# A change to a kernel

A Trainium2 kernel in raw Bass. Each change is traced through the code before it is run; then its result is given, and at the end why.

## The inputs

From the reference program:

~~~python
D_MODEL = 1024
BATCH = 1
SEQ = 512
DEPTH = 1
CTX_LEN = 256
GRID_W = 64
ROPE_THETA = 10000.0
NORM_EPS = 1e-6
Q_BLOCK = 128
A_HEADS = 4
A_HEAD_DIM = 64
A_WIDTH = A_HEADS * 2 * A_HEAD_DIM
B_HEADS = 8
B_NOPE = 64
B_ROPE = 32
B_VDIM = 64
B_Q_RANK = 256
B_KV_RANK = 128
B_WIDTH = B_HEADS * B_VDIM
MIX_WIDTH = A_WIDTH + B_WIDTH
IN_WIDTH = 3 * A_WIDTH + B_Q_RANK + B_KV_RANK + B_ROPE
SPLIT_POINTS = (A_WIDTH, 2 * A_WIDTH, 3 * A_WIDTH, 3 * A_WIDTH + B_Q_RANK,
                3 * A_WIDTH + B_Q_RANK + B_KV_RANK)
FFN_HIDDEN = -(-8 * D_MODEL // (3 * 256)) * 256
DEPTH_2 = 2
HEAD_DIM = 64
A_HEADS_2 = 8
A_KV_HEADS = 2
NB_KH_MAX = 8
NB_KW = 16
C_HEADS = 16
C_KV_HEADS = 2
C_WINDOW = 128
D_FF = 2816
CONV_W = 3
LN_EPS = 1e-5
RMS_EPS = 1e-6
NEG = -1e30
DN_ALPHA = (2 * DEPTH_2) ** 0.25
DN_BETA = (8 * DEPTH_2) ** -0.25
N_EVEN = (DEPTH_2 + 1) // 2
N_ODD = DEPTH_2 // 2
A_Q = A_HEADS_2 * HEAD_DIM
A_KV = A_KV_HEADS * HEAD_DIM
B_W = B_HEADS * HEAD_DIM
def setup_inputs(seed=0):
    out = dict(first_inputs(seed))
    for name, value in second_inputs(seed + 1).items():
        if name != "x":
            out[name + "_2"] = value
    return out
def setup_inputs(seed=0):
    import zlib
    import numpy as np
    out = dict(_drawn_inputs(seed))
    spreads = {}
    factors = {'b_ada': 4.52,
     'q_a_norm': 8.0,
     'kv_a_norm': 8.0,
     'w_q_up': 2.722,
     'diff_lambda': 4.334,
     'diff_subln': 6.333,
     'ctx_2': 5.414,
     'ada_b_2': 5.933,
     'ev_q_gain_2': 8.0,
     'ev_k_gain_2': 8.0,
     'ev_rpb_2': 8.0,
     'od_sink_2': 8.0,
     'ffn_conv_b_2': 8.0}
    for name, (base, spread) in spreads.items():
        noise = np.random.default_rng([zlib.crc32(name.encode()), seed]).standard_normal(out[name].shape)
        drawn = base * np.exp(spread * noise) if base else spread * noise
        out[name] = __import__('jax').numpy.asarray(drawn.astype(out[name].dtype))
    for name, factor in factors.items():
        out[name] = (out[name] * factor).astype(out[name].dtype)
    return out
~~~

## The kernel

This version passes the check below. Parts that the changes do not touch are left out, as marked.

~~~python
import math
from contextlib import ExitStack
import numpy as np
import concourse.bass as bass
from concourse import mybir
F32 = mybir.dt.float32
F32R = mybir.dt.float32r
ALU = mybir.AluOpType
ACT = mybir.ActivationFunctionType
AX = mybir.AxisListType
P = 128
D = 1024
# ... lines 13 to 18 left out
LAT, CTX, ALL = (2, 3, 4, 5), (0, 1), (0, 1, 2, 3, 4, 5)
# ... lines 20 to 41 left out
        self.sem, self.unit, self.n, self.at, self.counting = sem, unit, 0, {}, True
    def up(self, key=0):
        self.n += self.unit
        self.at[key] = self.n
        return self.sem, self.unit
# ... lines 47 to 77 left out
class Kit:
    def __init__(self, nc, t, out, ctx):
        self.t, self.out = t, out
        def sb(name, n, dt=F32, st=ctx):
            return st.enter_context(nc.sbuf_tensor(name, [P, n], dt))
# ... lines 83 to 87 left out
        for L in (1, 2):
# ... lines 89 to 91 left out
        self.ACC = sb("ACC", 2048)
# ... lines 93 to 98 left out
        self.CS = sb("CS", 32)
        self.SM = sb("SM", 256)
        self.NLT = sb("NLT", 4)
        self.PS = ctx.enter_context(nc.psum_tensor("PS", [P, 8, 512], F32))
        self.att, self.split_att, self.ff = [], [], []
        for L in range(3):
# ... lines 105 to 156 left out
        self.dv_row = sig("dv_row")
# ... lines 158 to 161 left out
        self.dv_mod = sig("dv_mod")
# ... lines 163 to 217 left out
        self.ident, self.ones = self.con("ident"), self.con("ones")
        self.bank = {}
    def cols(self, name, i=0, n=None):
        a, b = CC[name]
        return self.COLS[:, a + i:(a + i + n) if n else b]
# ... lines 223 to 228 left out
    def mod(self, layer, vec, which):
        i = (layer * 8 + vec * 4 + which) * 8
        return self.MOD[:, i:i + 8]
    def ps(self, key):
        return self.PS[:, self.bank.get(key, 0), :]
# ... lines 234 to 236 left out
    def part(self, j, u):
        if j:
            return self.reg(0, 7168 + 2048 * u, 9216 + 2048 * u, 2)
        return self.ring(0, u + 1, 2, 1024)
# ... lines 241 to 267 left out
    def reg(self, L, a, b, c=None):
# ... lines 269 to 285 left out
    def halves(self, L):
        F, out = self.ff[L], []
        for part in ("HH", "HL"):
            out.append([(F[part] if gi == 0 else F[part + "c"])[:, 0:8 * len(tts) * P].rearrange("p (c t) -> p c t", c=8)
# ... lines 290 to 325 left out
    def scores(self, name, n):
        b = 2 * (n % 2) if name == "B" else self.ring_bank(n)
        return self.PS[:, b:b + 2, :].rearrange("p b n -> p (b n)")
    def turned_banks(self, name):
        return 4 if name == "B" else 6
    def result(self, name, q):
        return self.ps(("out", name, q))[:, 0:P] if name == "B" else self.PS[:, self.result_bank(name, q), 384:512]
# ... lines 333 to 343 left out
PROJ = [
    [("k", 512, 512, ALL), ("b", 1792, 160, CTX), ("b", 1536, 416, LAT), ("q", 0, 512, LAT), ("v", 1024, 512, ALL)],
    [("kva", 512, 256, ALL), ("qa", 0, 512, ALL), ("kb", 1280, 512, ALL), ("qb", 768, 512, ALL), ("vb", 1792, 512, ALL)],
    [("kva", 1024, 256, LAT + CTX), ("q2", 0, 512, LAT), ("q2", 512, 512, LAT)],
# ... lines 348 to 355 left out
WOUT_TT = [LAT, LAT + CTX, LAT]
CHUNKS = [WIDE, NARROW, WIDE]
PLAN = [ffn_plan(c) for c in CHUNKS]
GROUPS = [[(0, LAT)], [(0, LAT), (1, CTX)], [(0, LAT)]]
# ... lines 360 to 384 left out
def sync_program(k, e, w):
# ... lines 386 to 452 left out
    for j in range(2):
        for u in range(4):
            if (j, u) == (1, 3):
                first(0)
            e.dma_start(k.part(j, u), wk(t["w_ada"], 2 * u, 2, 1024 * j, 1024)).then_inc(*k.part_in[4 * j + u].up())
# ... lines 458 to 468 left out
    for L in (1, 2):
# ... lines 470 to 479 left out
def tensor_program(k, e, w):
    PS, ident, ones = k.PS, k.ident, k.ones
    rot = {"set": list(range(8)), "n": 0}
    freed = [[] for _ in range(8)]
    def take(key):
        b = rot["set"][rot["n"] % len(rot["set"])]
        rot["n"] += 1
        k.bank[key] = b
        for s in freed[b]:
            w.wait_ge(*s)
        return b
    def ada(first, last):
        for i in range(first, last):
# ... lines 493 to 495 left out
            for v in vecs(i):
                a = k.ACC[:, v * 1024:(v + 1) * 1024]
                w.wait_ge(*k.con_in())
                if j in (2, 5):
                    for h in range(2):
                        b = take(("ada", i, v, h))
                        w.wait_ge(*k.dv_ada((i, 7, v)))
                        m = e.matmul(PS[:, b, :], ones, a[:, h * 512:(h + 1) * 512], start=True, stop=True)
                        m.then_inc(*k.pe_ada.up((i, v, h) if h == 0 else (i, v)))
                        freed[b] = [k.dv_g((i, v, h))]
                else:
                    b = take(("ada", i, v))
                    w.wait_ge(*k.dv_ada((i, 7, v)))
                    for c in range(8):
                        m = e.matmul(PS[:, b, c:c + 1], a[:, c * P:(c + 1) * P], ones[:, 0:1], start=True, stop=True)
                    m.then_inc(*k.pe_ada.up((i, v)))
                    freed[b] = [k.dv_mod((layer, v, j))]
# ... lines 513 to 516 left out
    def turn_x(L, vec, tts, cs=range(8)):
        w.wait_ge(*k.con_in())
        for c in cs:
            b = take(("xt", L, vec, c))
            for i, tt in enumerate(tts):
                w.wait_ge(*k.x_ready(L, tt))
                m = e.transpose(PS[:, b, i * P:(i + 1) * P], k.x(tt)[:, c * P:(c + 1) * P], ident)
            m.then_inc(*k.pe_xt.up((L, vec, c)))
            freed[b] = [k.dv_ht((L, vec, c)) if c % 2 else k.ac_ht((L, vec, c))]
# ... lines 526 to 537 left out
    def turn(L, u, kind, tt):
        base = scratch(L, u)
        if kind == "b":
            if tt >= 2:
                w.wait_ge(*k.ac_plain((L, u, "cq")))
                b = take(("cq", u))
                for i in range(2):
                    m = e.transpose(PS[:, b, i * P:(i + 1) * P], k.X[:, base + i * P:base + (i + 1) * P], ident)
                m.then_inc(*k.pe_turn.up(("cq", u)))
                freed[b] = [k.dv_turned(("cq", u))]
            w.wait_ge(*k.ac_plain((L, u, "ckv")))
            b = take(("turn", L, u))
            e.transpose(PS[:, b, 0:P], k.X[:, base + 512:base + 640], ident).then_inc(*k.pe_turn.up((L, u)))
            freed[b] = [k.dv_turned((L, u))]
            return
        w.wait_ge(*tile_done(k, L, u, kind, tt))
        b = take(("turn", L, u))
        for i in range(1 if kind == "kva" else 4):
            m = e.transpose(PS[:, b, i * P:(i + 1) * P], k.X[:, base + i * P:base + (i + 1) * P], ident)
        m.then_inc(*k.pe_turn.up((L, u)))
        freed[b] = [k.dv_turned((L, u)) if turned_by_dve(L, u) else k.ac_turned((L, u))]
    def project(L):
        have, late = set(), []
        hh, hl = k.ht(L)
        for pi, (kind, c0, n, tts) in enumerate(PROJ[L]):
            parts = [[x.rearrange("p (a b) -> p a b", a=4) for x in k.weights(L, h, n)] for h in range(2)]
            pairs = unit_pairs(L, pi)
            for pair in pairs:
# ... lines 566 to 572 stand in the diff
                    for b, (u, _, _, tt) in zip(bs, pair):
                        s = slice(tt * P, (tt + 1) * P)
                        for i in range(4):
                            c = 4 * h + i
                            w.wait_ge(*k.dv_plo((L, pi, h, i // 2)))
                            w.wait_ge(*k.ac_hth((L, vec, c)))
                            e.matmul(PS[:, b, 0:n], hh[:, c, s], wh[:, i, :], start=c == 0, stop=False)
                            e.matmul(PS[:, b, 0:n], hh[:, c, s], wl[:, i, :], start=False, stop=False)
                            w.wait_ge(*k.dv_htl((L, vec, c)))
                            m = e.matmul(PS[:, b, 0:n], hl[:, c, s], wh[:, i, :], start=False, stop=c == 7)
                        if h == 1:
                            m.then_inc(*k.pe_proj.up((L, u)))
                            freed[b] = bank_after(L, u, kind, tt)
                    if h == 0:
                        if pair is pairs[-1]:
                            m.then_inc(*k.pe_half.up((L, pi)))
# ... lines 589 to 601 left out
    class Att:
        def __init__(self, name, n_pt):
            self.name, self.n_pt, self.n, self.outs = name, n_pt, 0, 0
            for b in range(6):
                for s in freed[b]:
# ... lines 607 to 617 left out
        def turn(self, i, at, ready):
            T = PS[:, 4:6, :].rearrange("p b n -> p (b n)")
            Pt = k.att[0]["HT"][:, at * 768:(at + 1) * 768]
            for h, a in enumerate((0, 4)):
# ... lines 622 to 625 left out
                for c in range(a, min(6, a + 4)):
                    m = e.transpose(T[:, c * P:(c + 1) * P], Pt[:, c * P:(c + 1) * P], ident)
                m.then_inc(*k.pe_pt.up((self.name, i, h)))
                self.item[("turned", h)] = i
        def out_pair(self, p, n_p, vs):
# ... lines 631 to 633 left out
            for s in freed[b]:
# ... lines 635 to 638 left out
            for c in range(6):
                for j in range(2):
                    o = (n_p + (2 * p + j) % self.n_pt) * 768 + c * P
                    m = e.matmul(PS[64 * j:64 * j + 64, b, 0:P], vs[j](c), k.att[0]["HT"][:, o:o + P],
                                 start=c == 0, stop=c == 5)
            m.then_inc(*k.pe_out.up((self.name, p)))
            freed[b] = [k.ac_out((self.name, p))]
        def close(self):
            for b in range(4):
                freed[b] = [k.ac_exp((self.name, self.n - 1))]
            freed[4] = [k.ac_ptc((self.name, self.item[("turned", 0)]))]
            freed[5] = [k.dv_ptc((self.name, self.item[("turned", 1)]))]
    class PairAtt:
        def __init__(self, name, L, n_p, n_pt):
            self.name, self.n_p, self.n_pt, self.HT = name, n_p, n_pt, k.att[L]["HT"]
        def free(self, b):
            for s in freed[b]:
                w.wait_ge(*s)
        def score_pair(self, p, mms):
# ... lines 658 to 665 left out
            for n in (2 * p, 2 * p + 1):
                for b in range(2):
                    freed[k.ring_bank(n) + b] = [k.ac_exp((self.name, n))]
        def turn(self, i, at, nkt, ready):
            T = PS[:, 6:8, :].rearrange("p b n -> p (b n)")
            Pt = self.HT[:, at * 768:at * 768 + nkt * P]
            for h, a in enumerate(range(0, nkt, 4)):
                w.wait_ge(*ready)
                self.free(6 + h)
                for c in range(a, min(nkt, a + 4)):
                    m = e.transpose(T[:, c * P:(c + 1) * P], Pt[:, c * P:(c + 1) * P], ident)
                m.then_inc(*k.pe_pt.up((self.name, i, h)))
                freed[6 + h] = [k.dv_ptc((self.name, i)) if h else k.ac_ptc((self.name, i))]
# ... lines 679 to 685 left out
        def out_one(self, i, v):
# ... lines 687 to 692 left out
            freed[b] = [k.ac_out((self.name, i))]
        def out_pair(self, p, vs, nkt):
# ... lines 695 to 703 left out
            freed[b] = [k.ac_out((self.name, p))]
# ... lines 705 to 742 left out
    def w_out(L, bg):
        for x in (k.dv_end, k.ac_end, k.pl_end):
            w.wait_ge(*x(("att", L)))
        for i, n in out_order(L):
            tt = WOUT_TT[L][i]
            xh, xl = k.out_parts(L, i)
            b = take(("wo", L, tt, n))
            for c in range(8):
                wh, wl = k.out_weights(L, n, c // 4)
                x = slice(c * P, (c + 1) * P)
                w.wait_ge(*k.ac_xh((L, tt, c // 4)))
                w.wait_ge(*k.dv_wolo((L, n, c // 4, c % 4 // 2)))
                e.matmul(PS[:, b, :], xh[:, x], wh[:, c % 4, :], start=c == 0, stop=False)
                e.matmul(PS[:, b, :], xh[:, x], wl[:, c % 4, :], start=False, stop=False)
                w.wait_ge(*(k.pl_xl if L == 1 else k.dv_xl)((L, tt, c // 4)))
                m = e.matmul(PS[:, b, :], xl[:, x], wh[:, c % 4, :], start=False, stop=c == 7)
            m.then_inc(*k.pe_wout.up((L, tt) if n else (L, tt, 0)))
            freed[b] = [k.dv_yg(("wo", L, tt, n))]
            if n:
                step(bg, 3 if L == 0 else (3, 1, 1, 1, 0, 0)[i])
    def ffn(L, bg):
        F, plan, chunks, groups = k.ff[L], PLAN[L], CHUNKS[L], GROUPS[L]
        HH, HL = k.halves(L)
        for gi, (vec, tts) in enumerate(groups):
            for c in range(8):
                b = take(("fx", L, gi, c))
                for i, tt in enumerate(tts):
                    w.wait_ge(*k.mid_ready(L, tt))
                    m = e.transpose(PS[:, b, i * P:(i + 1) * P], k.x(tt)[:, c * P:(c + 1) * P], ident)
                m.then_inc(*k.pe_xt.up(("f", L, gi, c)))
                freed[b] = [k.dv_y(("fx", L, gi, c)) if c % 2 else k.ac_y(("fx", L, gi, c))]
        def up(pi, gi, wh, wl):
            T = len(groups[gi][1]) * P
            def three(b, j, c, first, last):
                h_, l_ = wh[:, c, j * P:(j + 1) * P], wl[:, c, j * P:(j + 1) * P]
                e.matmul(PS[:, b, 0:T], h_, HH[gi][:, c, :], start=first, stop=False)
                e.matmul(PS[:, b, 0:T], h_, HL[gi][:, c, :], start=False, stop=False)
                return e.matmul(PS[:, b, 0:T], l_, HH[gi][:, c, :], start=False, stop=last)
            if pi == 0:
                bs = [take(("up", L, pi, gi, j)) for j in range(2)]
                for c in range(8):
                    w.wait_ge(*k.dv_lo(("fx", L, gi, c)))
                    w.wait_ge(*k.dv_wlo((L, pi, c // 4)))
                    for j in range(2):
                        m = three(bs[j], j, c, c == 0, c == 7)
                        if c == 7:
                            m.then_inc(*k.pe_up.up((L, pi, gi, j)))
            else:
                bs = []
                for j in range(2):
                    bs.append(take(("up", L, pi, gi, j)))
                    for c in range(8):
                        w.wait_ge(*k.dv_wlo((L, pi, c // 4)))
                        m = three(bs[j], j, c, c == 0, c == 7)
                    m.then_inc(*k.pe_up.up((L, pi, gi, j)))
            if L == 0:
                freed[bs[0]], freed[bs[1]] = [k.ac_y((L, pi, gi))], [k.dv_y((L, pi, gi))]
            else:
                freed[bs[0]], freed[bs[1]] = [k.dv_y((L, pi, gi, 0))], [k.dv_y((L, pi, gi, 1))]
        def down(pi, gi, tt, b, c, n, us):
# ... lines 803 to 805 left out
            s = slice((tt - groups[gi][1][0]) * P, (tt - groups[gi][1][0] + 1) * P)
            for i in range(n):
# ... lines 808 to 810 left out
                e.matmul(PS[:, b, :], ah, wh[:, i, :], start=first, stop=False)
                e.matmul(PS[:, b, :], ah, wl[:, i, :], start=False, stop=False)
                m = e.matmul(PS[:, b, :], al, wh[:, i, :], start=False, stop=last)
            return m
        ups = [pi for pi, q in enumerate(plan) if q[0] == "up"]
        for pi, q in enumerate(plan):
# ... lines 817 to 825 left out
            if g < len(chunks) - 1:
                if c == 0:
                    bs = {tt: take(("down", L, g, h, tt)) for _, tts in groups for tt in tts}
                for gi, (vec, tts) in enumerate(groups):
                    for tt in tts:
                        m = down(pi, gi, tt, bs[tt], c, n, us)
                        if c + n == len(us):
                            m.then_inc(*k.pe_down.up((L, g, h, tt)))
                            freed[bs[tt]] = [k.dv_yg((L, g, h, tt))]
                        elif (gi, tt) == (len(groups) - 1, tts[-1]):
                            m.then_inc(*k.pe_down.up((L, pi)))
            elif h == 1:
                for gi, (vec, tts) in enumerate(groups):
                    for tt in tts:
                        for hh in range(2):
                            b = take(("down", L, g, hh, tt))
                            m = down(pi - 1 + hh, gi, tt, b, 0, n, us)
                            m.then_inc(*k.pe_down.up((L, g, hh, tt)))
                            freed[b] = [k.dv_yg((L, g, hh, tt))]
            step(bg, 2)
        step(bg, 100)
    def rows(j):
        w.wait_ge(*k.ac_cs())
# ... lines 849 to 875 stand in the diff
    rows(1)
    columns(1)
    project(0)
    scores_ready(0)
    rot["set"], rot["n"] = [6, 7], 0
    bg = ada(1, 4)
    a = PairAtt("A", 0, 6, 2)
    QT, KT, V = k.reg(0, 0, 2048, 4), k.reg(0, 2048, 5120, 4), k.reg(0, 5120, 8192, 6)
    for i in range(16):
        h, tt = i // 4, LAT[i % 4]
        a.score_pair(i, [full_mm(QT[64 * s:64 * s + 64, h, (tt - 2) * P:(tt - 1) * P], KT[64 * s:64 * s + 64, h, :])
                         for s in range(2)])
        if i >= 3:
            a.out_one(i - 3, lambda c, h=(i - 3) // 4: V[:, c, h * P:(h + 1) * P])
        if i >= 2:
# ... lines 891 to 897 left out
    rot["set"], rot["n"] = list(range(8)), 0
    CQT, CKVT, _ = k.latents()
    todo = []
    def turn_up(g, i, kind):
# ... lines 902 to 904 left out
        b = take(("turn", "up", n))
        o = (n % 3) * 640
        for h in range(4):
            m = e.transpose(PS[0:96, b, h * P:(h + 1) * P], k.X[:, o + 96 * h:o + 96 * h + 96], ident)
        m.then_inc(*k.pe_turn.up(("up", n)))
        freed[b] = [k.dv_turned(("up", n)) if n % 2 else k.ac_turned(("up", n))]
    def turn_cat(tt):
        w.wait_ge(*k.dv_sub(("cat", tt)))
        b = take(("cat", tt))
        for i in range(4):
            m = e.transpose(PS[:, b, i * P:(i + 1) * P], k.x(tt)[:, i * P:(i + 1) * P], ident)
        m.then_inc(*k.pe_turn.up(("cat", tt)))
        freed[b] = [k.ac_cat(tt)]
    w.wait_ge(*k.dv_turned((0, 11)))
    for g in range(2):
        wq, wkv = k.ring(0, 2 + 2 * g, 2, 384), k.ring(0, 3 + 2 * g, 1, 512)
        for i in range(10):
            n = 10 * g + i
            tt = LAT[i] if i < 4 else ALL[i - 4]
            if i < 4:
                w.wait_ge(*k.ring_in[2 + 2 * g](("qup", g)))
                b = take(("proj", "up", n))
                for c in range(2):
                    m = e.matmul(PS[:, b, 0:384], CQT[:, c, (tt - 2) * P:(tt - 1) * P], wq[:, c, :], start=c == 0, stop=c == 1)
                m.then_inc(*k.pe_proj.up(("qup", g, tt)))
            else:
                w.wait_ge(*k.ring_in[3 + 2 * g](("kvup", g)))
                b = take(("proj", "up", n))
                e.matmul(PS[:, b, :], CKVT[:, tt * P:(tt + 1) * P], wkv[:, 0, :], start=True,
                         stop=True).then_inc(*k.pe_proj.up(("kvup", g, tt)))
            freed[b] = [k.ac_plain(("up", n))]
            if n == 0:
                for x in LAT:
# ... lines 938 to 944 left out
    rot["set"], rot["n"] = [6, 7], 0
# ... lines 946 to 950 left out
    for g in range(2):
        QB, KB, VB = b_views(k, g)
        for hp in range(2):
            for tt in LAT:
# ... lines 955 to 958 left out
    rot["set"], rot["n"] = list(range(8)), 0
# ... lines 960 to 965 left out
    for L in (1, 2):
        project(L)
        rot["set"], rot["n"] = [6, 7], 0
# ... lines 969 to 972 left out
        rot["set"], rot["n"] = list(range(8)), 0
# ... lines 974 to 987 left out
def scratch_free(k, L, u):
    spilled = [k.spilled[tt](L) for tt in (ALL if L == 1 else LAT)] if L else []
    if L == 0:
# ... lines 991 to 994 left out
        return [k.pe_turn((0, u - 4))] + ([k.pl_kr((0, u - 4))] if UNITS[0][u - 4][2:] in [("b", tt) for tt in LAT] else [])
# ... lines 996 to 1018 left out
def turned_to(k, L, u):
    _, pi, kind, tt = UNITS[L][u]
    at, lat = slice(tt * P, (tt + 1) * P), slice((tt - 2) * P, (tt - 1) * P)
# ... lines 1022 to 1039 left out
def layer1_items(k):
# ... lines 1041 to 1043 left out
    for part in range(2):
        for hp in range(4):
            for tt in ALL:
                mm, vs = [], []
                for h in ((hp, hp + 4) if part == 0 else (2 * hp, 2 * hp + 1)):
                    s, c = (h // 4, h % 4) if part == 0 else (h % 2, h // 2)
                    q = (QA if part == 0 else QB)[64 * s:64 * s + 64, c, tt * P:(tt + 1) * P]
                    kt = KA[64 * s:64 * s + 64, :] if part == 0 else KB[64 * s:64 * s + 64, c, :]
                    mm.append([(0, 512, q, kt[:, 0:512]), (512, 256, q, kt[:, 512:768])] if tt >= 2 else
                              [(0, 256, q, kt[:, 0:256])])
                    if part == 0:
# ... lines 1055 to 1058 left out
                out.append({"mm": mm, "v": vs, "nk": nk, "nkt": nk // P, "tt": tt, "col": 4 * part + hp,
                            "bias": [2 * hp, 2 * hp + 1] if part and tt >= 2 else None})
    return out
def layer2_items(k):
    QA, KA, VA = k.reg(2, 0, 4096, 8), k.reg(2, 4096, 4864), k.reg(2, 4864, 5632, 6)
    out = []
    for hp in range(8):
        for tt in LAT:
# ... lines 1067 to 1080 left out
def layer0_items(k):
    out = []
    for g in range(2):
        QB, KB, VB = b_views(k, g)
        for hp in range(2):
            for tt in LAT:
# ... lines 1087 to 1119 left out
def vector_program(k, e, w):
    PS, X = k.PS, k.X
    def ada(first, last):
        for i in range(first, last):
            layer, j, _ = ADA[i]
            for c in range(8):
                raw = k.ADAW[:, c % 2 * 1024:(c % 2 + 1) * 1024]
                for v in vecs(i):
                    a, col = k.ACC[:, v * 1024:(v + 1) * 1024], (16 if layer else 0) + v * 8 + c
                    w.wait_ge(*k.ada_landed(i, c))
                    w.wait_ge(*k.ac_cs())
                    if c == 0:
                        if ada_before(i, v) is not None:
                            w.wait_ge(*k.pe_ada((ada_before(i, v), v)))
                        e.tensor_scalar(a, raw, k.CS[:, col:col + 1], None, ALU.mult).then_inc(*k.dv_ada.up((i, c, v)))
                    else:
                        w.wait_ge(*k.dv_ada((i, c - 1, v)))
                        e.scalar_tensor_tensor(out=a, in0=raw, scalar=k.CS[:, col:col + 1], in1=a, op0=ALU.mult,
                                               op1=ALU.add).then_inc(*k.dv_ada.up((i, c, v)))
# ... lines 1139 to 1141 left out
            for v in vecs(i):
                if j in (2, 5):
                    w.wait_ge(*k.gate_in[2 * v + (j == 5)](layer))
                    for h in range(2):
                        g = k.gate(v, j)[:, h * 512:(h + 1) * 512]
                        w.wait_ge(*k.pe_ada((i, v, 0) if h == 0 else (i, v)))
                        e.tensor_tensor(g, g, k.ps(("ada", i, v, h)), ALU.add).then_inc(*k.dv_g.up((i, v, h)))
                else:
                    w.wait_ge(*k.pe_ada((i, v)))
                    e.scalar_tensor_tensor(out=k.mod(layer, v, {0: 0, 1: 1, 3: 2, 4: 3}[j]), in0=k.ps(("ada", i, v))[:, 0:8],
                                           scalar=1.0 if j in (1, 4) else 0.0, in1=k.cols("ba", layer * 48 + j * 8, 8),
                                           op0=ALU.add, op1=ALU.add).then_inc(*k.dv_mod.up((layer, v, j)))
# ... lines 1154 to 1157 left out
    def variance(key, ss, a, inv, eps):
        e.tensor_scalar(a, ss, inv, eps, ALU.mult, ALU.add).then_inc(*k.dv_var.up(key))
# ... lines 1160 to 1162 left out
    def turn_x(L, vec, tts):
        off, n = tts[0] * P, len(tts) * P
        sh, sc = k.mod(L, vec, 0), k.mod(L, vec, 1)
        hh, hl = k.ht(L)
        def low(c):
            w.wait_ge(*k.ac_hth((L, vec, c)))
            e.tensor_tensor(hl[:, c, off:off + n], k.turn_place(L, c, n), hh[:, c, off:off + n].bitcast(F32),
                            ALU.subtract).then_inc(*k.dv_htl.up((L, vec, c)))
        for c in range(8):
            if c % 2:
                w.wait_ge(*k.pe_xt((L, vec, c)))
                w.wait_ge(*k.dv_mod((L, vec, 0)))
                w.wait_ge(*k.dv_mod((L, vec, 1)))
                if c >= 4:
                    w.wait_ge(*k.dv_htl((L, vec, c - 4)))
                elif vec != int(L != 2):
                    w.wait_ge(*k.dv_htl((L, 1 - vec, c + 4)))
                e.tensor_scalar(k.turn_place(L, c, n), k.ps(("xt", L, vec, c))[:, 0:n], sc[:, c:c + 1], sh[:, c:c + 1],
                                ALU.mult, ALU.add).then_inc(*k.dv_ht.up((L, vec, c)))
            if c >= 2:
                low(c - 2)
        low(6)
        low(7)
# ... lines 1186 to 1205 left out
    def head_norm(L, u, src, n, gain, base, width, dst, perm):
# ... lines 1207 to 1210 left out
        e.tensor_reduce(ss, heads(sq, n), AX.X, ALU.add).then_inc(*k.dv_sum.up(key))
# ... lines 1212 to 1245 left out
        ps, base = k.ps(("proj", L, u)), scratch(L, u)
# ... lines 1247 to 1293 left out
    def project(L):
# ... lines 1295 to 1299 left out
        for pi in range(len(PROJ[L])):
            pairs = unit_pairs(L, pi)
            for pair in pairs:
                vec = int(pair[0][3] < 2)
                if vec not in have:
                    have.add(vec)
                    turn_x(L, vec, CTX if vec else LAT)
# ... lines 1307 to 1321 left out
    def lowest(s, table, start, out):
        return e.tensor_tensor_reduce(out=s, in0=s, in1=table, scale=-1.0, scalar=start, op0=ALU.add, op1=ALU.min, accum_out=out)
# ... lines 1324 to 1331 left out
    def mix(i):
# ... lines 1333 to 1341 left out
        e.scalar_tensor_tensor(out=pa, in0=pb, scalar=rho, in1=pa, op0=ALU.mult, op1=ALU.add).then_inc(*k.dv_p.up(("A", i)))
    def pt_tail(name, L, n, nkt, n_p, n_pt):
# ... lines 1344 to 1349 left out
        e.tensor_copy(k.att[L]["HT"][:, o + 512:o + nkt * P], PS[:, k.turned_banks(name) + 1, 0:nkt * P - 512]).then_inc(*k.dv_ptc.up((name, n)))
    def out_weights_low(L, n, h, i):
        hi, lo = k.out_weights(L, n, h)
        x = slice(2 * i, 2 * i + 2)
# ... lines 1354 to 1404 left out
    def layer_norm(stage, L, tt, ready):
# ... lines 1406 to 1424 left out
        if tt == last_tile(L):
            w.wait_ge(*k.dv_sub(key))
            w.wait_ge(*k.lg_in[1]((stage, L)))
            e.tensor_tensor(x, x, lg[:, 1024:2048], ALU.add).then_inc(*k.dv_ln.up(key))
# ... lines 1429 to 1440 left out
    def w_out(L, bg):
# ... lines 1442 to 1447 left out
        def low(i):
            xh, xl = k.out_parts(L, i)
            tt = WOUT_TT[L][i]
            for h in range(2):
                x = slice(h * 512, h * 512 + 512)
# ... lines 1453 to 1463 left out
        for i, tt in enumerate(WOUT_TT[L]):
            for n in range(2):
# ... lines 1466 to 1474 left out
                if L:
# ... lines 1476 to 1478 left out
                    e.scalar_tensor_tensor(out=k.x(tt)[:, n * 512:(n + 1) * 512], in0=old, scalar=ALPHA, in1=y, op0=ALU.mult,
                                           op1=ALU.add).then_inc(*k.dv_x.up(("wo", L, tt, n)))
# ... lines 1481 to 1487 left out
    def ffn(L, bg):
# ... lines 1489 to 1492 left out
        at = {x: i for i, x in enumerate(order)}
        def split_up(pi):
# ... lines 1495 to 1499 left out
            for i, x in enumerate((slice(0, half), slice(half, a * b))):
                w.wait_ge(*k.ac_whi((L, pi, i)))
                e.tensor_tensor(lo[:, x], raw[:, x], hi[:, x].bitcast(F32), ALU.subtract).then_inc(*k.dv_wlo.up((L, pi, i)))
        def residual(g, h, tt):
# ... lines 1504 to 1520 left out
            if L > 0 and g == 0:
                e.scalar_tensor_tensor(out=xs, in0=xs, scalar=ALPHA, in1=y, op0=ALU.mult,
                                       op1=ALU.add).then_inc(*k.dv_x.up((L, g, h, tt)))
            else:
                w.wait_ge(*x_added(k, L, g - 1, h, tt))
                e.tensor_tensor(xs, xs, y, ALU.add).then_inc(*k.dv_x.up((L, g, h, tt)))
# ... lines 1527 to 1536 left out
        for gi, (vec, tts) in enumerate(groups):
            T = len(tts) * P
            sh, sc = k.mod(L, vec, 2), k.mod(L, vec, 3)
# ... lines 1540 to 1546 left out
            for c in range(8):
                if c % 2:
                    y = F["TMP"][:, c % 4 * 512:c % 4 * 512 + T]
                    w.wait_ge(*k.pe_xt(("f", L, gi, c)))
                    w.wait_ge(*k.dv_mod((L, vec, 3)))
                    w.wait_ge(*k.dv_mod((L, vec, 4)))
# ... lines 1553 to 1556 left out
                    e.tensor_scalar(y, k.ps(("fx", L, gi, c))[:, 0:T], sc[:, c:c + 1], sh[:, c:c + 1], ALU.mult,
                                    ALU.add).then_inc(*k.dv_y.up(("fx", L, gi, c)))
# ... lines 1559 to 1563 left out
        for pi, q in enumerate(plan):
# ... lines 1565 to 1569 left out
            if q[0] == "up":
                i = ups.index(pi)
                for gi, (vec, tts) in enumerate(groups):
                    T = len(tts) * P
                    ps = [k.ps(("up", L, pi, gi, j)) for j in range(2)]
# ... lines 1575 to 1580 left out
                    else:
                        z = y[1]
                        for j in range(2):
                            ch = (L - 1) * 132 + j * 22 + q[2]
                            w.wait_ge(*k.ac_y((L, pi, gi, j)))
                            e.scalar_tensor_tensor(out=y[j][:, 1:T], in0=ps[j][:, 0:T - 1], scalar=k.cols("cw", ch, 1),
                                                   in1=y[j][:, 1:T], op0=ALU.mult, op1=ALU.add).then_inc(*k.dv_conv.up((L, pi, gi, j)))
                            w.wait_ge(*k.dv_conv((L, pi, gi, j)))
                            e.scalar_tensor_tensor(out=y[j][:, 0:T - 1], in0=ps[j][:, 1:T], scalar=k.cols("cw", ch + 88, 1),
                                                   in1=y[j][:, 0:T - 1], op0=ALU.mult, op1=ALU.add).then_inc(*k.dv_y.up((L, pi, gi, j)))
# ... lines 1591 to 1603 left out
                        for tt in tts:
                            residual(g, 0, tt)
                            if late is not None:
                                after(late)
                            residual(g, 1, tt)
                            late = tt
                    after(late)
            step(bg, 2)
        step(bg, 100)
    for tt in ALL:
        rms(("x", tt), tt, [])
    LT, lt, lam4 = k.reg(0, 0, 128), k.small("lam", 0, 0, 2), k.rows("lam").rearrange("p (a c b) -> p a c b", a=2, c=2)
    w.wait_ge(*k.row_in())
    e.tensor_tensor(heads(LT, 2), lam4[:, :, 0, :], lam4[:, :, 1, :], ALU.mult).then_inc(*k.dv_sum.up("lam"))
    w.wait_ge(*k.dv_sum("lam"))
    e.tensor_reduce(lt, heads(LT, 2), AX.X, ALU.add).then_inc(*k.dv_lam.up("sum"))
# ... lines 1620 to 1630 stand in the diff
    e.tensor_tensor(k.NLT[:, 0:1], lt[:, 1:2], lt[:, 0:1], ALU.subtract).then_inc(*k.dv_lam.up("diff"))
    w.wait_ge(*k.dv_lam("diff"))
    e.tensor_scalar(k.NLT[:, 0:1], k.NLT[:, 0:1], -LAM_INIT, None, ALU.add).then_inc(*k.dv_lam.up("neg"))
    e.tensor_scalar(k.NLT[:, 1:2], k.cols("sub"), 1.0 - LAM_INIT, None, ALU.mult).then_inc(*k.dv_lam.up("sub"))
    project(0)
    w.wait_ge(*k.dv_lam("neg"))
    def a_tail(i):
        w.wait_ge(*k.pe_pt(("A", i, 1)))
        if i >= 2:
            w.wait_ge(*k.pe_out(("A", i - 2)))
        o = (6 + i % 2) * 768
        e.tensor_copy(k.att[0]["HT"][:, o + 512:o + 768], PS[:, 7, 0:256]).then_inc(*k.dv_ptc.up(("A", i)))
    w.wait_ge(*k.pe_proj((0, UNITS[0][-1][0])))
    bg = ada(1, 4)
    for i in range(18):
        if i < 16:
# ... lines 1647 to 1658 left out
    for i, tt in enumerate(LAT):
        w.wait_ge(*k.ac_sq(("cat", i)))
        e.tensor_reduce(ss[:, 4 * i:4 * i + 4], heads(X[:, 512 * i:512 * i + 512], 4), AX.X,
                        ALU.add).then_inc(*k.dv_sum.up(("cat", i)))
# ... lines 1663 to 1666 left out
    for i, tt in enumerate(LAT):
# ... lines 1668 to 1677 left out
            e.tensor_scalar(QB[:, :, i * P:(i + 1) * P], src, S_B, None, ALU.mult).then_inc(*k.dv_turned.up(("up", n)))
        else:
            e.tensor_copy(KB[:, :, (i - 4) * P:(i - 3) * P], src).then_inc(*k.dv_turned.up(("up", n)))
    w.wait_ge(*k.pe_end("A"))
    for g in range(2):
        for i in range(10):
            n = 10 * g + i
            o, tt = n % 3 * 640, LAT[i] if i < 4 else ALL[i - 4]
# ... lines 1686 to 1694 left out
                e.tensor_copy(ov[:, :, 0:64], ps[:, :, 0:64]).then_inc(*k.dv_bank.up(("up", n)))
# ... lines 1696 to 1703 left out
    for L in (1, 2):
# ... lines 1705 to 1716 left out
def scalar_program(k, e, w):
    t, PS, X = k.t, k.PS, k.X
# ... lines 1719 to 1735 left out
    def turn_x(L, vec, tts):
        off, n = tts[0] * P, len(tts) * P
        sh, sc = k.mod(L, vec, 0), k.mod(L, vec, 1)
        hh, _ = k.ht(L)
        def high(c):
            w.wait_ge(*(k.dv_ht((L, vec, c)) if c % 2 else k.ac_ht((L, vec, c))))
            copy(hh[:, c, off:off + n], k.turn_place(L, c, n)).then_inc(*k.ac_hth.up((L, vec, c)))
        for c in range(8):
            if c % 2 == 0:
                w.wait_ge(*k.pe_xt((L, vec, c)))
                w.wait_ge(*k.dv_mod((L, vec, 0)))
                w.wait_ge(*k.dv_mod((L, vec, 1)))
                if c >= 4:
                    w.wait_ge(*k.dv_htl((L, vec, c - 4)))
                elif vec != int(L != 2):
                    w.wait_ge(*k.dv_htl((L, 1 - vec, c + 4)))
                e.activation(k.turn_place(L, c, n), k.ps(("xt", L, vec, c))[:, 0:n], ACT.Identity, bias=sh[:, c:c + 1],
                             scale=sc[:, c:c + 1]).then_inc(*k.ac_ht.up((L, vec, c)))
            if c >= 2:
                high(c - 2)
        high(6)
        high(7)
    def split(L, pi, h):
# ... lines 1759 to 1764 left out
        for i, x in enumerate((slice(0, 2 * n), slice(2 * n, 4 * n))):
# ... lines 1766 to 1781 left out
        ps, base = k.ps(("proj", L, u)), 0 if kind in ("v", "vb") else scratch(L, u)
# ... lines 1783 to 1815 left out
    def project(L):
        have, late = set(), []
        if L == 0:
            have.add(1)
            turn_x(0, 1, CTX)
        split(L, 0, 1)
        for pi in range(len(PROJ[L])):
            pairs = unit_pairs(L, pi)
            for pair in pairs:
                vec = int(pair[0][3] < 2)
                if vec not in have:
                    have.add(vec)
                    turn_x(L, vec, CTX if vec else LAT)
# ... lines 1829 to 1841 left out
    def power(name, L, n, nk, at, sign=1.0):
# ... lines 1843 to 1845 left out
    def out_weights_high(L, n, h, i):
        hi, _ = k.out_weights(L, n, h)
        x = slice(2 * i, 2 * i + 2)
# ... lines 1849 to 1852 left out
    def pairs(name, L):
        items = items_of(k, L)
        n_p, n_pt = (5, 3) if L == 0 else (4, 4)
        def pt_head(n):
# ... lines 1857 to 1860 left out
            copy(k.att[L]["HT"][:, o:o + width], PS[:, k.turned_banks(name), 0:width]).then_inc(*k.ac_ptc.up((name, n)))
# ... lines 1862 to 1902 left out
    def w_out(L):
# ... lines 1904 to 1909 left out
        def high(i):
# ... lines 1911 to 1914 left out
            for h in range(2):
                x = slice(h * 512, h * 512 + 512)
# ... lines 1917 to 1930 left out
    def ffn(L):
        F, plan, chunks, groups = k.ff[L], PLAN[L], CHUNKS[L], GROUPS[L]
        HH, _ = k.halves(L)
        ups = ups_of(L)
        def split_up(pi):
# ... lines 1936 to 1942 left out
            for i, x in enumerate((slice(0, half), slice(half, a * b))):
                copy(hi[:, x], raw[:, x]).then_inc(*k.ac_whi.up((L, pi, i)))
        split_up(0)
        for gi, (vec, tts) in enumerate(groups):
# ... lines 1947 to 1953 left out
            for c in range(8):
                if c % 2 == 0:
                    w.wait_ge(*k.pe_xt(("f", L, gi, c)))
                    w.wait_ge(*k.dv_mod((L, vec, 3)))
                    w.wait_ge(*k.dv_mod((L, vec, 4)))
# ... lines 1959 to 1968 left out
        for pi, q in enumerate(plan):
# ... lines 1970 to 1973 left out
            if q[0] == "up":
                i = ups.index(pi)
                us = chunks[q[1]]
                for gi, (vec, tts) in enumerate(groups):
                    T = len(tts) * P
                    y = [F["TMP"][:, tmp_place(L, i, gi, j) * 512:tmp_place(L, i, gi, j) * 512 + T] for j in range(2)]
                    for j in range(1 if L == 0 else 2):
                        w.wait_ge(*k.pe_up((L, pi, gi, j)))
                        w.wait_ge(*tmp_free(k, L, i, gi, j))
                        ps = k.ps(("up", L, pi, gi, j))[:, 0:T]
                        if L == 0:
                            e.activation(y[0], ps, ACT.Silu).then_inc(*k.ac_y.up((L, pi, gi)))
                        else:
                            ch = j * 22 + q[2]
                            w.wait_ge(*k.col_in())
                            e.activation(y[j], ps, ACT.Identity, bias=k.cols("cb", (L - 1) * 44 + ch, 1),
                                         scale=k.cols("cw", (L - 1) * 132 + 44 + ch, 1)).then_inc(*k.ac_y.up((L, pi, gi, j)))
# ... lines 1991 to 2008 left out
    e.dma_start(k.COLS[:, :], t["cols"]).then_inc(*k.col_in.up())
# ... lines 2010 to 2016 left out
    e.activation(k.CS[:, :], k.cols("c", 0, 32), ACT.Silu).then_inc(*k.ac_cs.up())
# ... lines 2018 to 2023 left out
    for j in range(2):
        w.wait_ge(*k.pe_shift((j, 0)))
        copy(k.ACC[0:2, j * 1024:j * 1024 + 512], k.ps(("row", j, 0))[0:2, :]).then_inc(*k.ac_row.up(j))
# ... lines 2027 to 2029 left out
    def a_head(i):
# ... lines 2031 to 2034 left out
        copy(k.att[0]["HT"][:, o:o + 512], PS[:, 6, :]).then_inc(*k.ac_ptc.up(("A", i)))
# ... lines 2036 to 2098 left out
    for L in (1, 2):
# ... lines 2100 to 2112 left out
def gpsimd_program(k, e, w):
# ... lines 2114 to 2133 left out
    def projected(L, u, kind, tt):
# ... lines 2135 to 2140 left out
        if kind in ("k", "q"):
            e.tensor_tensor(at(0, 512), at(512, 512), at(1024, 512), ALU.add).then_inc(*k.pl_rope.up((L, u)))
        elif kind == "b":
            e.tensor_tensor(k.latents()[2][:, tt, :], at(1024, 32), at(1088, 32), ALU.add).then_inc(*k.pl_kr.up((L, u)))
        elif kind in ("qa", "q2"):
            o1, o2 = (2048, 2560) if kind == "qa" else (512, 1024)
            e.tensor_tensor(at(0, 512).rearrange("p (j s d) -> p s j d", s=2, j=4),
                            at(o1, 512).rearrange("p (s j d) -> p s j d", s=2, j=4),
                            at(o2, 512).rearrange("p (s j d) -> p s j d", s=2, j=4), ALU.add).then_inc(*k.pl_rope.up((L, u)))
        else:
            o1, o2 = (512, 640) if L == 1 else (128, 256)
            e.tensor_tensor(at(0, 128), at(o1, 128), at(o2, 128), ALU.add).then_inc(*k.pl_rope.up((L, u)))
# ... lines 2153 to 2169 left out
        at = k.ln_gain(stage, L)
# ... lines 2171 to 2176 left out
    def layer_norm(stage, L, tt):
# ... lines 2178 to 2182 left out
        e.tensor_tensor(x, x, k.ln_gain(stage, L)[:, 1024:2048], ALU.add).then_inc(*k.pl_x.up((stage, L, tt)))
    def w_out(L, blocks):
# ... lines 2185 to 2189 left out
        for i, tt in enumerate(WOUT_TT[L]):
            if L:
                w.wait_ge(*k.spilled[tt](L) if tt in LAT or L == 1 else k.spilled[tt](1))
# ... lines 2193 to 2219 left out
        for i, tt in enumerate(LAT):
            y = [k.reg(0, 13568 + 512 * ((2 * i + n) % 4), 14080 + 512 * ((2 * i + n) % 4)) for n in range(2)]
            w.wait_ge(*k.old_in[tt](("wo", 0)))
            for n in range(2):
                w.wait_ge(*k.dv_yg(("wo", 0, tt, n)))
                e.tensor_tensor(k.x(tt)[:, n * 512:(n + 1) * 512], old[i][:, n * 512:(n + 1) * 512], y[n],
                                ALU.add).then_inc(*k.pl_x.up(("wo", 0, tt, n)))
# ... lines 2227 to 2230 left out
    def ffn(L):
        F, plan, chunks, groups = k.ff[L], PLAN[L], CHUNKS[L], GROUPS[L]
        ups, at = ups_of(L), {x: i for i, x in enumerate(residuals(L))}
# ... lines 2234 to 2248 left out
        def residual(g, h, tt):
# ... lines 2250 to 2257 left out
            e.tensor_tensor(xs, xs, F["YS"][:, r % n_ys * 512:(r % n_ys + 1) * 512], ALU.add).then_inc(*k.pl_x.up((L, g, h, tt)))
# ... lines 2259 to 2300 left out
    for n in range(20):
        o, i = n % 3 * 640, n % 10
        ov = heads(X[:, o:o + 384], 4)
        if i < 4:
            w.wait_ge(*k.dv_rope(("up", n)))
            e.tensor_tensor(ov[:, :, 64:96], heads(X[:, o + 384:o + 512], 4), heads(X[:, o + 512:o + 640], 4),
                            ALU.add).then_inc(*k.pl_rope.up(("up", n)))
        else:
            w.wait_ge(*(k.pe_turn(("up", n - 3)) if n >= 3 else k.dv_sum(("cat", 3))))
            e.tensor_copy(ov[:, :, 64:96], bc_mid(KR[:, i - 4, :], 4)).then_inc(*k.pl_kr.up(("up", n)))
# ... lines 2311 to 2316 left out
    for L in (1, 2):
# ... lines 2318 to 2363 left out
def constants():
# ... lines 2365 to 2373 left out
    row, col = (tok // 64).astype(np.float32), (tok % 64).astype(np.float32)
# ... lines 2375 to 2403 left out
def kernel(**inputs):
# ... lines 2405 to 2410 left out
    cols = np.concatenate(
# ... lines 2412 to 2443 left out
~~~

## The check

Each version is built for the chip and then run in the instruction-level simulator with its race detector on. The run must end, and the outputs must be finite and agree with the reference within bounds. A version can fail by a data race, a semaphore race, a deadlock, NaN or inf, wrong values, a read of memory that it has not written, or a refusal by the build. The simulator fills memory that was never written with NaN and refuses most reads of bytes that still belong to an earlier tile. The race detector takes semaphore waits and drains, with what follows from them, as order. Queue order serves between TensorE's matmuls and transposes, except in the row-tile case below; on another engine it does not order a compute instruction's write after an earlier compute instruction's read, whatever the distance. It also counts as data races, when nothing orders them, two engines on one PSUM bank and 32-partition quadrant, reads included; two matmuls from different row tiles of one tiling mode into one bank and quadrant; and two Pool instructions in which different Q7 cores both read or both write the same 16 partitions, the cores being counted from each operand's start partition. A wait on an engine's compute instruction covers its earlier compute instructions. Most reads of SBUF or PSUM bytes last written under another tensor's name are refused, padding included.

## Change 1, to the kernel above

~~~diff
--- before.py
+++ after.py
@@ -566,7 +566,7 @@
                 vec = int(pair[0][3] < 2)
                 if vec not in have:
                     have.add(vec)
-                    turn_x(L, vec, CTX if vec else LAT, range(5, 8) if L == 0 and vec else range(8))
+                    turn_x(L, vec, CTX if vec else LAT, range(4, 8) if L == 0 and vec else range(8))
                 bs = [take(("proj", L, x[0])) for x in pair]
                 for h in range(2):
                     wh, wl = parts[h]
@@ -849,27 +849,29 @@
         for kk in range(8):
             w.wait_ge(*k.part_in[4 * j + kk // 2]())
             for h in range(2):
-                m = e.matmul(PS[0:2, row_banks[j][h], :], k.CS[:, kk:kk + 9:8], k.part(j, kk // 2)[:, kk % 2, h * 512:(h + 1) * 512],
+                m = e.matmul(PS[64 * h:64 * h + 2, row_banks[j][h], :], k.CS[:, kk:kk + 9:8], k.part(j, kk // 2)[:, kk % 2, h * 512:(h + 1) * 512],
                              start=kk == 0, stop=kk == 7)
                 if kk == 7:
                     m.then_inc(*k.pe_shift.up((j, h)))
             if (j, kk) == (0, 1):
                 m.then_inc(*k.pe_shift.up("first"))
     def columns(j):
-        b = take(("shift", j))
+        bs = [take(("shift", j, h)) for h in range(2)]
         w.wait_ge(*k.con_in())
         for c in range(8):
             w.wait_ge(*(k.dv_row(j) if c >= 4 else k.ac_row(j)))
-            m = e.transpose(PS[:, b, 2 * c:2 * c + 2], k.ACC[0:2, j * 1024 + c * P:j * 1024 + (c + 1) * P], ident[0:2, 0:2])
+            r = slice(64, 66) if c >= 4 else slice(0, 2)
+            m = e.transpose(PS[:, bs[c // 4], 2 * c:2 * c + 2], k.ACC[r, j * 1024 + c * P:j * 1024 + (c + 1) * P], ident[r, r])
         m.then_inc(*k.pe_shift.up(("columns", j)))
-        freed[b] = [k.dv_mod((0, 0, j))]
+        for b in bs:
+            freed[b] = [k.dv_mod((0, 0, j))]
     row_banks = [[take(("row", j, h)) for h in range(2)] for j in range(2)]
     for j in range(2):
         freed[row_banks[j][0]], freed[row_banks[j][1]] = [k.ac_row(j)], [k.dv_row(j)]
     rows(0)
     b = rot["n"]
-    rot["n"] += 1
-    turn_x(0, 1, CTX, range(5))
+    rot["n"] += 2
+    turn_x(0, 1, CTX, range(4))
     after_turns, rot["n"] = rot["n"], b
     columns(0)
     rot["n"] = after_turns
@@ -1620,11 +1622,14 @@
     w.wait_ge(*k.col_in())
     for j in range(2):
         w.wait_ge(*k.pe_shift((j, 1)))
-        e.tensor_copy(k.ACC[0:2, j * 1024 + 512:j * 1024 + 1024], k.ps(("row", j, 1))[0:2, :]).then_inc(*k.dv_row.up(j))
+        e.tensor_copy(k.ACC[64:66, j * 1024 + 512:j * 1024 + 1024], k.ps(("row", j, 1))[64:66, :]).then_inc(*k.dv_row.up(j))
         w.wait_ge(*k.pe_shift(("columns", j)))
         for v in (1, 0):
-            e.scalar_tensor_tensor(out=k.mod(0, v, j), in0=k.ps(("shift", j))[:, v:16:2], scalar=float(j), in1=k.cols("ba", 8 * j, 8),
-                                   op0=ALU.add, op1=ALU.add).then_inc(*k.dv_mod.up((0, v, j)))
+            for h in range(2):
+                x = slice(4 * h, 4 * h + 4)
+                m = e.scalar_tensor_tensor(out=k.mod(0, v, j)[:, x], in0=k.ps(("shift", j, h))[:, v + 8 * h:8 * h + 8:2], scalar=float(j),
+                                           in1=k.cols("ba", 8 * j, 8)[:, x], op0=ALU.add, op1=ALU.add)
+            m.then_inc(*k.dv_mod.up((0, v, j)))
         if j == 0:
             split(0, 0, 0)
     w.wait_ge(*k.ac_lam())
~~~

### Trace

1. The hunks, in order.
- `project`: the deferred context turns become `range(4, 8)`.
- `rows`: half `h` is written at PSUM partitions `64*h..64*h+1` of `row_banks[j][h]`.
- `columns`: two banks `("shift", j, 0/1)`; chunks c ≥ 4 read `ACC[64:66]` with `ident[64:66, 64:66]`; both banks are freed on `dv_mod((0, 0, j))`.
- Prologue: two rotation slots are reserved; four early turns instead of five.
- Vector: the `dv_row` copy moves to partitions 64:66; each `mod` write splits in two, with one `dv_mod` increment on the second.

2. Bank rotation, `b = set[n % 8]`. `row_banks` takes n = 0..3, so banks 0,1 (j=0) and 2,3 (j=1). Then `b = 4`, n becomes 6. The early turns c = 0..3 take banks 6, 7, 0, 1, and `after_turns = 10`. `columns(0)` takes banks 4 and 5. `columns(1)` takes n = 10, 11, banks 2 and 3. `project(0)` starts at n = 12, where the old code started at 11. Every c in 0..7 of `("xt", 0, 1, c)` is still turned once, in rising order.

3. Can the prologue waits be met? Banks 0 and 1 wait on `ac_row(0)` and `dv_row(0)`, which need only `rows(0)`. Banks 4 and 5 have empty `freed` lists. Banks 2 and 3 wait on `ac_row(1)` and `dv_row(1)`, which need `pe_shift((1, h))` from `rows(1)`, already issued. `dv_row(1)` also follows `split(0, 0, 0)` in the vector stream; the old `columns(1)` waited for `dv_row(1)` at c = 4 in any case, so no new edge arises there.

4. First pairs of `project(0)`. Part "k" runs over ALL, so `pair[0][3]` is tile 0 and vec = 1 (the printed scalar program also turns `(0, 1)` first). The body of `unit_pairs` is left out.
- c=4: n=12, bank 4, waits `dv_mod((0,0,0))`.
- c=5: bank 5, same wait.
- c=6: bank 6, waits `ac_ht((0,1,0))`.
- c=7: bank 7, waits `dv_ht((0,1,1))`.
- Projection banks: n=16, 17, banks 0 and 1, waiting `ac_ht((0,1,2))` and `dv_ht((0,1,3))`.
Does any of these need later TensorE work? `ac_ht((0,1,0))` needs `pe_xt((0,1,0))` and `dv_mod((0,1,0/1))`, all from the prologue. `dv_ht((0,1,1))` is preceded on VectorE by the mod writes and the lambda steps. `dv_ht((0,1,3))` follows `low(0)`, which waits `ac_hth((0,1,0))`; `high(0)` follows `ac_ht` of c=2, whose transpose was early. The condition `vec != int(L != 2)` is false for vec 1, L 0. All are reachable.

5. The latent turns of the next pair: n = 18..25, banks 2,3,4,5,6,7,0,1. Banks 2 and 3 wait `dv_mod((0,0,1))`. Banks 4..7 wait `ac_ht`/`dv_ht` of `(0,1,4..7)`, whose transposes are already issued. Banks 0 and 1 (c = 6, 7) wait `bank_after` of the first pair's units. In the old rotation the early turns took 5,6,7,0,1, `columns(1)` bank 2, c=5..7 banks 3,4,5, the first pair banks 6,7, and the latent turns 0..7, so c = 6, 7 landed on the first pair's banks as well. The extra shift banks move the first pair and the latent turns by two, with the same dependency shape afterwards. The rotation is reset to `[6, 7]` after `project(0)`, and reuse goes through `freed` and `k.ps(key)`; the `Att`/`PairAtt` opening waits are partly left out.

6. `rows`: output `PS[64:66, bank, :]`, 512 fp32, one bank. Operands start at SBUF partition 0 with K = 128, so only the column tile differs. The Trainium skill, "TensorE: Matmul & The Clock Gate", says the column position is the output's start partition, at 0/32/64/96; 64 qualifies. `start=kk == 0` clears quadrant 2 of bank 1 (or 3) only, and each half has its own bank, so neither group disturbs the other's bits. All `rows` matmuls share one row tile, so queue order holds.

7. Vector copy: reads `ps(("row", j, 1))[64:66]` after `pe_shift((j, 1))`, which sits on the kk = 7 matmul of h = 1. It writes `ACC[64:66, j*1024+512 : +1024]`; input and output both start at 64. ScalarE reads the other bank at 0:2 unchanged. For j = 0 a later writer of those ACC bytes is `ada(1, 4)` on VectorE, after `pe_proj` of the last unit, which covers the column transposes.

8. `columns`: c = 0..3 use rows 0:2 and write columns 0..7 of `bs[0]`; c = 4..7 use rows 64:66 and write columns 8..15 of `bs[1]`. These are two row tiles. Do they share a bank? Within one call they do not: banks 4/5, then 2/3. `ident[64:66, 64:66]` is a 2×2 identity starting at the same partition as the data. The ACC columns read for c ≥ 4 are `j*1024+512..+1023` at 64:66, exactly those written in step 7, behind `dv_row(j)`.

9. Does the single `pe_shift(("columns", j))` increment on c = 7 (row tile 64) cover c = 0..3 (row tile 0)? The check states that a wait on an engine's compute instruction covers its earlier compute instructions, and the same skill page says matmuls end in program order, which makes one increment on the last tile sound. The vector read of `bs[0]` is therefore ordered.

10. Cross-row-tile neighbours on the new banks. Banks 4 and 5 had no earlier writer. Bank 3 was written by `rows(1)`, h = 1, at quadrant 2; the row-64 transposes write it after the `dv_row(1)` wait, which follows `pe_shift((1,1))`. Bank 2 is ordered through `ac_row(1)`. The next writers of 4, 5, 2, 3 wait `dv_mod((0,0,j))`, which follows `pe_shift(("columns", j))`. Each crossing has a semaphore chain.

11. Mod writes. For h = 1: `v+8:16:2` gives columns 8,10,12,14 (v=0) or 9,11,13,15 (v=1), which are chunks 4..7, into `mod[:, 4:8]` with bias columns 4:8. For h = 0: `v:8:2`, chunks 0..3. All columns read were written on 128 partitions. The two writes are disjoint, with one PSUM input each. The increment on h = 1 covers h = 0, and `dv_mod((0,0,j))` is last (v order 1, 0), so it frees both banks after all four reads. The number of `dv_mod` increments is unchanged. Both v read the banks from VectorE alone.

12. Weighing. No cycle appears in steps 3 to 5, every bank reuse has a wait, and indices agree. The riskiest new access is the row-64 transpose group, kept off the row-0 group's bank by `bs[c // 4]` and ordered to its reader by `w.wait_ge(*k.pe_shift(("columns", j)))`. The remaining doubt is how the builder treats a 2-partition transpose at start 64, and the left-out waits. The forecast is a pass.

Verdict before the run: it passes the check (chance of passing: 80 in 100).

### Result

The version passed the check. It also gave the right result on a Trainium2 chip.

## Why change 1 passed

A near version failed with a data race:

~~~text
PsumBankConflict: PSUM bank conflict (core 0): PE WRITE(PS) and the earlier PE WRITE(PS) both use PSUM bank 4, partitions 0-31, and nothing orders them: the earlier instruction is PE instruction #30 and engine PE is only synchronized with PE instructions through #16. PSUM collision: two Tensor Engine matmuls from different row tiles (stationary operands at SBUF partitions 0 and 64, tiling mode 32x128) write the same PSUM bank quadrant (partitions 0-127 and 0-127) without ordering. The PE array runs different row tiles of one tiling mode concurrently; on trn2 this is NRT error 1004 (PSUM_COLLISION) at 4 or more fp32 columns per matmul and silently wrong sums at 1-2 columns.
[cut]
~~~

From that version to this one (the hunks that bear on the fault; 2 others are left out):

~~~diff
--- before.py
+++ after.py
@@ -857,12 +857,13 @@
                 m.then_inc(*k.pe_shift.up("first"))
     def columns(j):
-        b = take(("shift", j))
+        bs = [take(("shift", j, h)) for h in range(2)]
         w.wait_ge(*k.con_in())
         for c in range(8):
             w.wait_ge(*(k.dv_row(j) if c >= 4 else k.ac_row(j)))
             r = slice(64, 66) if c >= 4 else slice(0, 2)
-            m = e.transpose(PS[:, b, 2 * c:2 * c + 2], k.ACC[r, j * 1024 + c * P:j * 1024 + (c + 1) * P], ident[r, r])
+            m = e.transpose(PS[:, bs[c // 4], 2 * c:2 * c + 2], k.ACC[r, j * 1024 + c * P:j * 1024 + (c + 1) * P], ident[r, r])
         m.then_inc(*k.pe_shift.up(("columns", j)))
-        freed[b] = [k.dv_mod((0, 0, j))]
+        for b in bs:
+            freed[b] = [k.dv_mod((0, 0, j))]
     row_banks = [[take(("row", j, h)) for h in range(2)] for j in range(2)]
     for j in range(2):
@@ -870,6 +871,6 @@
     rows(0)
     b = rot["n"]
-    rot["n"] += 1
-    turn_x(0, 1, CTX, range(5))
+    rot["n"] += 2
+    turn_x(0, 1, CTX, range(4))
     after_turns, rot["n"] = rot["n"], b
     columns(0)
~~~

The change holds because each row tile in `columns` gets its own PSUM bank. Chunks c ≥ 4 now read `ACC` and `ident` at `slice(64, 66)` and chunks 0..3 at `slice(0, 2)`, so one loop issues transposes from two row tiles, and no wait orders the two groups: `dv_row(j)` follows `pe_shift((j, 1))` and no transpose of `columns(j)`.

The near version kept `b = take(("shift", j))` and wrote all eight chunks into it. After `row_banks` takes 0..3, that bank is 4 for j = 0. The message names bank 4 and stationary operands at partitions 0 and 64, so the pair is likely a c < 4 and a c ≥ 4 transpose of `columns(0)`. The rule comes from the message, and the Trainium skill, "PSUM — Partial Sum Buffer", agrees: different row tiles of one tiling mode must not write one bank and quadrant together, and at 1-2 columns the sums go silently wrong. These transposes write 2 columns; that version on a chip: not run. The original kernel's single bank was safe because every chunk read partitions 0:2.

`PS[:, bs[c // 4], 2 * c:2 * c + 2]` separates them: banks 4/5, then 2/3. `rot["n"] += 2` with `range(4)` puts the early turns on banks 6, 7, 0, 1, and `freed[b] = [k.dv_mod((0, 0, j))]` on both banks orders the next writers.

The trace in hindsight. Step 8 decided it: it identified the two row tiles and found them on separate banks, 4/5 and then 2/3, the line the near version lacked. Steps 4 and 5 rested on left-out code (`unit_pairs`, `bank_after`, the `Att`/`PairAtt` opening waits); step 4 inferred the first pair's vec = 1 from part "k" running over ALL, with the scalar program as support, and both steps took two units per pair. The build, the simulator pass and the correct chip run settle the open doubt about a transpose with operands at partitions 64:66, and show no deadlock or race from the left-out waits under the shifted rotation.

To carry over. When a change moves the operands of some matmuls or transposes to another SBUF start partition, list the PSUM bank and quadrant each row tile writes, and check that different row tiles of one tiling mode use different banks or quadrants, or have between them a wait that orders the later write after the earlier one, or an explicit drain. Then recount the bank rotation and the free-waits for every added bank.
